# A change to a kernel

A Trainium2 kernel in raw Bass. Each change is traced through the code before it is run; then its result is given, and at the end why.

## The inputs

From the reference program:

~~~python
D_MODEL = 1024
BATCH = 1
SEQ = 512
DEPTH = 2
GRID_W = 64
CTX_LEN = 256
N_MIXERS = 2
N_A_LAYERS = (DEPTH + N_MIXERS - 1) // N_MIXERS
N_B_LAYERS = DEPTH // N_MIXERS
D_RNN = D_MODEL
CONV_W = 4
LRU_BLOCKS = 8
LRU_BLOCK = D_RNN // LRU_BLOCKS
LRU_C = 8.0
MLA_HEADS = 16
QK_NOPE = 64
QK_ROPE = 32
QK_DIM = QK_NOPE + QK_ROPE
V_DIM = 64
Q_LORA = 384
KV_LORA = 256
ROPE_FREQS = QK_ROPE // 4
ROPE_BASE = 10000.0
Q_BLOCK = 128
ATTN_SCALE = QK_DIM ** -0.5
N_EXPERTS = 16
D_EXPERT = 1024
CAPACITY_FACTOR = 2
EPS = 1e-6
kernel_name = "hybrid_rglru_mla_ecmoe_dit"
_drawn_inputs = setup_inputs
def setup_inputs(seed: int = 0) -> dict:
    key = jax.random.key(seed)
    ks = jax.random.split(key, 32)
    f32 = jnp.float32
    nrm = lambda k, shape, s: jax.random.normal(k, shape, f32) * s
    a0 = jax.random.uniform(ks[12], (N_A_LAYERS, 2, D_RNN), f32, 0.9, 0.999)
    return {
        "x": nrm(ks[0], (BATCH, SEQ, D_MODEL), 1.0),
        "c": nrm(ks[1], (BATCH, D_MODEL), 1.0),
        "ctx": nrm(ks[2], (BATCH, CTX_LEN, D_MODEL), 1.0),
        "c_ctx": nrm(ks[3], (D_MODEL,), 1.0),
        "ada_w": nrm(ks[4], (DEPTH, D_MODEL, 6 * D_MODEL), 0.5 * D_MODEL ** -0.5),
        "ada_b": nrm(ks[5], (DEPTH, 6 * D_MODEL), 0.01),
        "norm_mix": 1.0 + nrm(ks[6], (DEPTH, D_MODEL), 0.01),
        "norm_ffn": 1.0 + nrm(ks[7], (DEPTH, D_MODEL), 0.01),
        "norm_final": 1.0 + nrm(ks[8], (D_MODEL,), 0.01),
        "lru_w_in": nrm(ks[9], (N_A_LAYERS, D_MODEL, 2 * D_RNN), D_MODEL ** -0.5),
        "lru_conv_w": nrm(ks[10], (N_A_LAYERS, CONV_W, D_RNN), CONV_W ** -0.5),
        "lru_conv_b": nrm(ks[11], (N_A_LAYERS, D_RNN), 0.01),
        "lru_gate_w": nrm(ks[13], (N_A_LAYERS, 2, 2, LRU_BLOCKS, LRU_BLOCK, LRU_BLOCK), LRU_BLOCK ** -0.5),
        "lru_gate_b": nrm(ks[14], (N_A_LAYERS, 2, 2, D_RNN), 0.01),
        "lru_lambda": jnp.log(a0) - jnp.log1p(-a0),
        "lru_w_out": nrm(ks[15], (N_A_LAYERS, D_RNN, D_MODEL), D_RNN ** -0.5),
        "mla_w_in": nrm(ks[16], (N_B_LAYERS, D_MODEL, Q_LORA + KV_LORA + QK_ROPE), D_MODEL ** -0.5),
        "mla_q_norm": 1.0 + nrm(ks[17], (N_B_LAYERS, Q_LORA), 0.01),
        "mla_kv_norm": 1.0 + nrm(ks[18], (N_B_LAYERS, KV_LORA), 0.01),
        "mla_w_uq": nrm(ks[19], (N_B_LAYERS, Q_LORA, MLA_HEADS * QK_DIM), Q_LORA ** -0.5),
        "mla_w_ukv": nrm(ks[20], (N_B_LAYERS, KV_LORA, MLA_HEADS * (QK_NOPE + V_DIM)), KV_LORA ** -0.5),
        "mla_w_o": nrm(ks[21], (N_B_LAYERS, MLA_HEADS * V_DIM, D_MODEL), (MLA_HEADS * V_DIM) ** -0.5),
        "moe_router": nrm(ks[22], (DEPTH, D_MODEL, N_EXPERTS), D_MODEL ** -0.5),
        "moe_w_up": nrm(ks[23], (DEPTH, N_EXPERTS, D_MODEL, 2 * D_EXPERT), D_MODEL ** -0.5),
        "moe_w_down": nrm(ks[24], (DEPTH, N_EXPERTS, D_EXPERT, D_MODEL), D_EXPERT ** -0.5),
    }
def setup_inputs(seed=0):
    import zlib
    import numpy as np
    out = dict(_drawn_inputs(seed))
    spreads = {}
    factors = {'ctx': 2.748,
     'ada_b': 3.467,
     'norm_mix': 8.0,
     'norm_ffn': 8.0,
     'norm_final': 36.629,
     'lru_conv_b': 5.348,
     'lru_gate_b': 8.0,
     'mla_q_norm': 22.359,
     'mla_kv_norm': 24.216}
    for name, (base, spread) in spreads.items():
        noise = np.random.default_rng([zlib.crc32(name.encode()), seed]).standard_normal(out[name].shape)
        drawn = base * np.exp(spread * noise) if base else spread * noise
        out[name] = __import__('jax').numpy.asarray(drawn.astype(out[name].dtype))
    for name, factor in factors.items():
        out[name] = (out[name] * factor).astype(out[name].dtype)
    return out
~~~

## The kernel

This version passes the check below. Parts that the changes do not touch are left out, as marked.

~~~python
from contextlib import ExitStack
import numpy as np
import concourse.bass as bass
from concourse import mybir
ALU = mybir.AluOpType
ACT = mybir.ActivationFunctionType
F32 = mybir.dt.float32
F32R = mybir.dt.float32r
U32 = mybir.dt.uint32
AX_X = mybir.AxisListType.X
P = 128
RING = 8
BANK = 512
# ... lines 14 to 17 left out
class Chain:
    def __init__(self, eng, sem):
        self.eng, self.sem, self.n = eng, sem, 0
    def step(self, ins):
        self.n = self.n + 1
        ins.then_inc(self.sem, 1)
        self.eng.wait_ge(self.sem, self.n)
def build(nc, x, c, ctx, c_ctx, ada_w, ada_b, norm_mix, norm_ffn, norm_final, lru_w_in, lru_conv_w, lru_conv_b,
          lru_gate_w, lru_gate_b, lru_lambda, lru_w_out, mla_w_in, mla_q_norm, mla_kv_norm, mla_w_uq, mla_w_ukv,
          mla_w_o, moe_router, moe_w_up, moe_w_down, rope, out):
    TL, D = x.shape[1], x.shape[2]
    TC = ctx.shape[1]
    T = TL + TC
    KD = D // P
    TLT, TT = TL // P, T // P
    L, E = moe_router.shape[0], moe_router.shape[2]
    F = moe_w_down.shape[2]
    CAPL, CAPC = 2 * TL // E, 2 * TC // E
    CAP = [CAPL + CAPC, CAPL]
    FFT = [TT, TLT]
    QL, KVL = mla_q_norm.shape[1], mla_kv_norm.shape[1]
    ROPE = mla_w_in.shape[2] - QL - KVL
    H = 16
    NOPE = mla_w_uq.shape[2] // H - ROPE
    QK = NOPE + ROPE
    VD = mla_w_ukv.shape[2] // H - NOPE
    HG = 4
    NG = H // HG
    LAG = 3
    KQ, KKV = QL // P, KVL // P
# ... lines 48 to 57 left out
    NCH = 21
    EARLY = (14, 15, 16, 17, 18, 19, 20)
    chunks, slot_loads, slot_turns = [], [0] * NCH, [0] * NCH
    place = {}
    def chunk(name, slot):
        place[name] = (slot, slot_loads[slot] + 1, slot_turns[slot] + 1)
# ... lines 64 to 102 left out
        if name is not None and name not in place:
# ... lines 104 to 152 left out
    with ExitStack() as es:
        def sb(name, shape, dt=F32, st=es):
            return st.enter_context(nc.sbuf_tensor("sb_" + name, shape, dt))
        def sem(name):
            return es.enter_context(nc.semaphore(name))
        wide = es.enter_context(nc.psum_tensor("wide", [P, 4, BANK], F32))
        duo = es.enter_context(nc.psum_tensor("duo", [P, 2, BANK], F32))
# ... lines 160 to 200 left out
        st, (areaH, areaL, areaY, units, gmix, _) = phase(
            ("areaH", [P, 8, T], F32), ("areaL", [P, 8, T], F32), ("areaY", [P, 8, T], F32), ("units", [P, 13, T], F32),
            ("gmix", [P, 2, D], F32), ("keepw", [P, 2, D], F32))
        st.close()
        st, (hT_hi, hT_lo, _, _, w_hi0, w_lo0) = phase(
            ("hT_hi", [P, KD, T], F32R), ("hT_lo", [P, KD, T], F32R), ("keepY", [P, 8, T], F32), ("keepu", [P, 13, T], F32),
            ("w_hi0", [P, 2, KD, P], F32R), ("w_lo0", [P, 2, KD, P], F32R))
        st.close()
        st, (_, _, wo_a, Y_lo, _, wo_b, _, _, wo_c) = phase(
            ("out_x", [P, TT, D], F32), ("out_hT", [P, KD, 3 * P], F32), ("wo_a", [P, 3, D], F32R), ("Y_lo", [P, 8, T], F32R),
            ("out_xn", [P, TT, D], F32), ("wo_b", [P, 3, D], F32R), ("out_gap", [P, T], F32), ("out_gmix", [P, 2, D], F32),
            ("wo_c", [P, 2, D], F32R))
        st.close()
        st, (_, OT_hi, _, wo1_a, _, OT_lo, _, wo1_b) = phase(
            ("keep_x", [P, TLT, D], F32), ("OT_hi", [P, 2, KD, P], F32R), ("keep_gmix1", [P, D], F32), ("wo1_a", [P, 3, D], F32R),
            ("keep_rope", [P, P + 4 * TLT * FQ + 8 * HG * FQ], F32), ("OT_lo", [P, KD, TL], F32R), ("keep_xn3", [P, TLT - 1, D], F32),
            ("wo1_b", [P, 1, D], F32R))
# ... lines 218 to 220 left out
        st, (_, ckv_lo, cq_lo_b) = phase(("keep_xl", [P, TLT, D], F32), ("ckv_lo", [P, TT, KKV, P], F32R), ("cq_lo_b", [P, 4, P], F32R))
# ... lines 222 to 224 left out
        cqT, ckvT, _, ropes, rtmp = [sb(n, s, d, mla_keep) for n, s, d in (
# ... lines 226 to 233 left out
        sub, (OT, q_hi, q_lo, k_hi, k_lo, V, qtok, prob, PT, asum, uq_hi, kv_hi, cq_lo_a) = phase(
            ("OT", [P, KD, TL], F32), ("q_hi", [P, HG, TL], F32R), ("q_lo", [P, HG, TL], F32R),
            ("k_hi", [P, HG, T], F32R), ("k_lo", [P, HG, T], F32R),
            ("V", [P, TT, HG, VD], F32), ("qtok", [P, 2, HG, P], F32),
            ("prob", [P, LAG, T], F32), ("PT", [P, 2, 2, TT, P], F32), ("asum", [P, 3, 8], F32),
            ("uq_hi", [P, KQ, HG * QK], F32R), ("kv_hi", [P, KKV, 2, HG, VD], F32R), ("cq_lo_a", [P, 8, P], F32R))
        sub.close()
        sub, (_, xn3, hT3) = phase(("OTkeep", [P, KD, TL], F32), ("xn3", [P, TLT, D], F32), ("hT3", [P, KD, 3 * P], F32))
# ... lines 242 to 251 left out
        st, (_, gffn1) = phase(("keep_ring_x", [P, 9728 + (NCH - RING) * 2048], F32), ("gffn1", [P, D], F32))
        st.close()
        st, (_, ye1, ye_hi, pick, place_of, xg1, xT1, hid1) = phase(
            ("keep_x1", [P, TLT, D], F32), ("ye1", [P, D], F32), ("ye_hi", [P, D], F32R), ("pick", [P, TL], F32R),
            ("place_of", [P, TL], F32), ("xg1", [P, D], F32), ("xT1", [P, KD, P], F32), ("hid1", [P, BANK], F32))
        st.close()
        st, (_, nf) = phase(("keep_xg1", [P, 7 * D], F32), ("nf", [P, D], F32))
        st.close()
        st, (_, ye_lo) = phase(("keep_x1l", [P, TLT, D], F32), ("ye_lo", [P, D], F32R))
# ... lines 261 to 266 left out
        used = [sem(f"used{s}") for s in range(NCH)]
        s_const, s_parA, s_parB, s_router = [sem(n) for n in ("s_const", "s_parA", "s_parB", "s_router")]
# ... lines 269 to 275 left out
        s_hhi, s_hlo, s_whi, s_wlo = [sem(n) for n in ("s_hhi", "s_hlo", "s_whi", "s_wlo")]
# ... lines 277 to 301 left out
        s_mz, s_mzs, s_cqn, s_cqtr, s_cqT, s_qhi, s_khi = [sem(n) for n in (
            "s_mz", "s_mzs", "s_cqn", "s_cqtr", "s_cqT", "s_qhi", "s_khi")]
        s_q, s_qtok, s_qtr, s_qT, s_kv, s_krt, s_krl, s_kT = [sem(n) for n in (
            "s_q", "s_qtok", "s_qtr", "s_qT", "s_kv", "s_krt", "s_krl", "s_kT")]
        s_S, s_max, s_exp, s_pn, s_ptr, s_PTd, s_PTa, s_av, s_OT, s_rs = [sem(n) for n in (
            "s_S", "s_max", "s_exp", "s_pn", "s_ptr", "s_PTd", "s_PTa", "s_av", "s_OT", "s_rs")]
        s_krr, s_vp, s_V = sem("s_krr"), sem("s_vp"), sem("s_V")
        s_fin, s_out = sem("s_fin"), sem("s_out")
        s_dve, s_act = sem("s_dve"), sem("s_act")
        s_dloop = sem("s_dloop")
# ... lines 312 to 338 left out
        def out_w(lay, k):
            name = ("w_o" if lay else "lru_out", k // 2)
            half = slice((k % 2) * D, (k % 2 + 1) * D)
# ... lines 342 to 353 left out
        def key_job(j):
            part, pair = divmod(j, 2)
# ... lines 356 to 359 left out
        GW0, GW = 4 * KD, KQ + KKV
# ... lines 361 to 368 left out
        def turn_angles(eng, dst, src, n, t, done=None):
            x1 = src.rearrange("p n (a h f) -> p n a h f", a=2, h=2)[:, :, :, 0, :]
            x2 = src.rearrange("p n (a h f) -> p n a h f", a=2, h=2)[:, :, :, 1, :]
            o1 = dst.rearrange("p n (a h f) -> p n a h f", a=2, h=2)[:, :, :, 0, :]
            o2 = dst.rearrange("p n (a h f) -> p n a h f", a=2, h=2)[:, :, :, 1, :]
            cos, sin = [ropes[:, t, i, :].rearrange("p (a f) -> p a f", a=2).unsqueeze(1).to_broadcast([P, n, 2, FQ]) for i in range(2)]
            tmp = [rtmp[:, j, 0:n * 2 * FQ].rearrange("p (n a f) -> p n a f", n=n, a=2) for j in range(4)]
            for j, (a_, b_) in enumerate(((x1, cos), (x2, sin), (x1, sin), (x2, cos))):
                ins = eng.tensor_tensor(tmp[j], a_, b_, ALU.mult)
                if done:
                    ins.then_inc(done, 1)
            return ins, [(o1, tmp[0], tmp[1], ALU.subtract), (o2, tmp[2], tmp[3], ALU.add)]
        def mla_lhs(t):
            tile = slice(t * P, (t + 1) * P)
            return hT2[:, :, tile], hT2_hi[:, t, :].rearrange("p (k n) -> p k n", k=KD), hT2_lo[:, :, tile]
        MLA_W0, MLA_L0 = 3 * KD, KD + TT
        def cq_lo(k, t):
            at = t * KQ + k
            return cq_lo_a[:, at, :] if at < 8 else cq_lo_b[:, at - 8, :]
        def uq_w(g, k):
            slot, cols_ = place["uq", k][0], slice(g * HG * QK, (g + 1) * HG * QK)
            return ring[:, slot, cols_], uq_hi[:, k, :], ring_r[:, slot, cols_]
        def kv_w(g, k, part):
            cols_ = slice(g * BANK, (g + 1) * BANK)
            slot = place["ukv", k][0]
            at = slice(NOPE * part, NOPE * part + NOPE)
            w = ring[:, slot, cols_].rearrange("p (h n) -> p h n", h=HG)[:, :, at]
            if part == 1:
                return w, kv_hi[:, k, 1, :, :], ring_r[:, slot, cols_].rearrange("p (h n) -> p h n", h=HG)[:, :, at]
            return w, kv_hi[:, k, 0, :, :], (k_wlo0, k_wlo1)[k][:].rearrange("p (h n) -> p h n", h=HG)
        def mod_bank(i):
            return duo[:, 1, :] if i <= 3 else wide[:, 1, :] if i == 4 else wide[:, 3, :]
        def in_banks(p):
# ... lines 402 to 407 stand in the diff
            return turned[:, 0, :], turned[:, 1, :], duo[:, 0, :]
        def unit(u):
            (pair, t), hh = divmod(u // 2, TLT), u % 2
            return 2 * pair + hh, t, pair, hh
        def in_weights(p):
            return ring_at(in_name(p)).rearrange("p (k n) -> p k n", k=KD)[:, :, (blocks[p][1] % 2) * P:(blocks[p][1] % 2 + 1) * P]
        def seg(a, i):
            return a[:, 0:TL] if i == 0 else a[:, TL:T]
        block = es.enter_context(nc.Block())
        @block.sync
        def _(sp):
# ... lines 419 to 427 left out
            def load(name, slot, before):
                if before >= 1:
                    sp.wait_ge(used[slot], before)
# ... lines 431 to 505 left out
        def _(pe):
            mm = nc.tensor.matmul
# ... lines 508 to 518 left out
            def ada_chunk(i, k, *owed):
# ... lines 520 to 529 left out
                ins.then_inc(used[place[("ada", i, k)][0]], 1)
# ... lines 531 to 550 left out
            pe.wait_ge(s_parB, 96)
# ... lines 552 to 571 left out
            def first_blocks(last):
                done = [last]
                for k in range(KD):
                    pe.wait_ge(s_hlo, k + 1)
                    for p in range(2):
                        if k == 0:
                            pe.wait_ge(s_wlo, p + 1)
# ... lines 579 to 581 left out
            def in_project(p, *done):
# ... lines 583 to 588 left out
                pe.wait_ge(s_wlo, p + 1)
# ... lines 590 to 592 left out
            def gates(n, d):
# ... lines 594 to 607 left out
                mm(i_lat, w[:, KD + n, :], seg(xc, 0), start=True, stop=True).then_inc(s_gmm, 1)
# ... lines 609 to 627 left out
            def out_project(lay, s, names):
                n_t = FFT[lay]
                pe.wait_ge(s_router, 16 * L)
                def first_two():
# ... lines 632 to 644 left out
                    for t in range(2):
                        for k in range(KD):
                            if t == 0:
                                pe.wait_ge(s_wlo, W0[lay] + k + 1)
# ... lines 649 to 652 left out
                def product(t, k0, k1):
# ... lines 654 to 658 left out
                    for k in range(k0, k1):
                        _, w_hi, w_lo = out_w(lay, k)
# ... lines 661 to 664 left out
                        if t == n_t - 1 and k % 2 and k < KD - 1:
                            ins.then_inc(used[place[names[k // 2]][0]], 1)
# ... lines 667 to 678 left out
                def turn_logits(t):
# ... lines 680 to 682 left out
                    turn(duo[:, 1, 0:P], logit_parts[:]).then_inc(s_logt, 1)
# ... lines 684 to 690 left out
                else:
                    pe.wait_ge(s_OT, 2 * NG + 2)
# ... lines 693 to 748 left out
            def experts(lay):
# ... lines 750 to 760 left out
                def add_rows(p, t, halves=(0, 1)):
                    if t == 0 and halves[0] == 0:
                        pe.wait_ge(s_ylo, p + 1)
                    for n in halves:
# ... lines 765 to 767 left out
                        half = slice(n * BANK, (n + 1) * BANK)
                        mm(wide[:, 2 + n, :], pick[:, t * P:(t + 1) * P], ye_hi[:, half], start=True, stop=False)
                        mm(wide[:, 2 + n, :], pick[:, t * P:(t + 1) * P], ye_lo[:, half], start=False, stop=True).then_inc(s_acc, 1)
                def up(e, first):
# ... lines 772 to 775 left out
                    for group in range(0, KD, KD):
                        for k in range(group, group + KD):
# ... lines 778 to 784 left out
                            if lay == 1:
                                ins.then_inc(used[place["up", lay, e, k][0]], 1)
# ... lines 787 to 789 left out
                        if lay == 0:
                            for k in range(group, group + KD):
# ... lines 792 to 795 left out
                                ins.then_inc(used[place["up", lay, e, k][0]], 1)
# ... lines 797 to 815 left out
                def down(e):
# ... lines 817 to 822 left out
                    for h in range(2):
                        for c in (2 * h, 2 * h + 1):
# ... lines 825 to 830 left out
                            if lay == 1:
                                ins.then_inc(used[place["down", lay, e, c][0]], 1)
                                if e >= 2 and e % 2 == 0 and e < E - 2:
                                    add_rows(e // 2 - 1, c)
                    if lay == 0:
                        for c in range(4):
# ... lines 837 to 842 left out
                            ins.then_inc(used[place["down", lay, e, c][0]], 1)
# ... lines 844 to 862 left out
                if lay == 1:
                    add_last_rows()
            pe.wait_ge(s_sig, 2 * KD)
            idle_products(duo[:, 0, :], 20)
            out_project(0, 1, [("lru_out", j) for j in range(4)])
            turn_choice(0)
            experts(0)
            for k in range(KD):
# ... lines 871 to 876 stand in the diff
            idle_products(duo[:, 0, :], 7)
            for step in range(TT + 1):
                if step < TT:
                    t = step
                    if t >= 2:
                        pe.wait_ge(s_cqn, t - 1)
                    else:
                        pe.wait_ge(s_ye[0], E + 1)
# ... lines 885 to 888 left out
                    for k in range(KD):
                        if t == 0:
                            pe.wait_ge(s_wlo, MLA_W0 + k + 1)
                        _, w_hi, w_lo = mla_w(k)
                        for i, (lhs, w) in enumerate(((lhs_hi, w_hi), (lhs_lo, w_hi), (lhs_hi, w_lo))):
                            edge = dict(start=k == 0 and i == 0, stop=k == KD - 1 and i == 2)
                            if t < TLT:
                                mm(wide[:, b, 0:QL], lhs[:, k, :], w[:, 0:QL], **edge)
                            ins = mm(wide[:, b + 1, 0:MZ - QL], lhs[:, k, :], w[:, QL:MZ], **edge)
                        if t == TT - 1 and k in (2, 5):
                            ins.then_inc(used[place[("mla_in", k // 3)][0]], 1)
# ... lines 900 to 902 left out
                if step >= 1:
                    t = step - 1
                    pe.wait_ge(s_cqn, t + 1)
                    if step == TT - 2:
                        idle_products(wide[:, 2, :], 10)
                    if t >= 1:
                        pe.wait_ge(s_cqT, t)
                    for k in range(KQ if t < TLT else 0):
                        turn(duo[:, 0, k * P:(k + 1) * P], cqn[:, t % 2, k * P:(k + 1) * P])
                    for k in range(KKV):
                        ins = turn(duo[:, 1, k * P:(k + 1) * P], cqn[:, t % 2, QL + k * P:QL + (k + 1) * P])
# ... lines 914 to 923 stand in the diff
                    pe.wait_ge(*((s_kT, g * 4 + (j + 1)) if j else (s_OT, g * 2 + 2)))
                    if j == 0:
                        pe.wait_ge(s_wlo, GW0 + GW * (g + 1))
                    pair, cols_, n = key_job(j)
                    out = duo[:, 1, 0:n]
                    for k in range(KKV):
                        w_hi = kv_hi[:, k, 0, 2 * pair:2 * pair + 2, :].rearrange("p h n -> p (h n)")
                        w_lo = (k_wlo0, k_wlo1)[k][:, 2 * pair * NOPE:(2 * pair + 2) * NOPE]
                        c_hi, c_lo = ckvT[:, k, cols_], ckv_lo[:, cols_.start // P:cols_.stop // P, k, :]
                        ins = mm(out, w_hi, c_hi, start=k == 0, stop=False)
                        if g == NG - 1 and j == TLT - 2 and k == 0:
                            ins.then_inc(used[place["uq", KQ - 1][0]], 1)
                        mm(out, w_lo, c_hi, start=False, stop=False)
                        ins = mm(out.rearrange("p (t n) -> p t n", n=P), w_hi, c_lo, start=False, stop=k == KKV - 1)
                    ins.then_inc(s_kv, 1)
                def v_project(t):
                    if t == 3:
                        pe.wait_ge(s_kT, g * 4 + 5)
                    if t >= 4:
                        pe.wait_ge(s_V, g * 6 + (t - 1))
                    out = v_bank(t).rearrange("p (h n) -> p h n", h=HG)
                    for k in range(KKV):
                        _, w_hi, w_lo = kv_w(g, k, 1)
                        c_hi, c_lo = ckvT[:, k, t * P:(t + 1) * P], ckv_lo[:, t, k, :]
                        for i, (c, w) in enumerate(((c_hi, w_hi), (c_lo, w_hi), (c_hi, w_lo))):
                            ins = mm(out, c, w, start=k == 0 and i == 0, stop=k == KKV - 1 and i == 2)
# ... lines 950 to 971 stand in the diff
                    if t >= 2:
                        pe.wait_ge(s_qT, g * 4 + t)
# ... lines 974 to 984 stand in the diff
                    turn_queries(t)
                v_project(1)
                k_project(TLT - 1)
                pe.wait_ge(s_krl, 3)
                def scores(u):
                    h, t, _, _ = unit(u)
                    if h == 0:
                        pe.wait_ge(s_qT, g * 4 + (t + 2))
                    if u == 0:
                        pe.wait_ge(s_kT, g * 4 + 4)
                    if u == 1:
                        pe.wait_ge(s_V, g * 6 + 2)
                    if u == 2 * TLT:
                        pe.wait_ge(s_krl, 4)
                    pe.wait_ge(s_exp, g * 16 + (u + 1))
                    b = 2 * (u % 2)
                    for n, (q, k_) in enumerate(((q_hi, k_hi), (q_hi, k_lo), (q_lo, k_hi))):
                        q, edge = q[:, h, t * P:(t + 1) * P], dict(start=n == 0, stop=n == 2)
                        ins = mm(wide[:, b, :], q, k_[:, h, 0:TL], **edge)
                        if g == NG - 1 and u == TT - 2 and n == 0:
                            ins.then_inc(used[place["ukv", KKV - 1][0]], 1)
                        ins = mm(wide[:, b + 1, 0:TC], q, k_[:, h, TL:T], **edge)
                    ins.then_inc(s_S, 1)
                def turn_probs(u):
                    pe.wait_ge(s_pn, g * 16 + (u + 1))
                    pe.wait_ge(s_PTa, g * 16 + (u + 1))
# ... lines 1011 to 1013 left out
                    pe.wait_ge(s_PTd, g * 16 + (u + 1))
# ... lines 1015 to 1017 left out
                def values(w):
                    pe.wait_ge(s_PTa, g * 16 + (2 * w + 3))
                    pe.wait_ge(s_PTd, g * 16 + (2 * w + 3))
                    if w == 0:
                        pe.wait_ge(s_V, g * 6 + 6)
                    _, t, pair, _ = unit(2 * w)
# ... lines 1024 to 1047 left out
        def _(act):
# ... lines 1049 to 1073 left out
            def plain(t):
                act.wait_ge(s_xtr, 2 * t + 1)
                fn(areaL[:, 0:4, t * P:(t + 1) * P], turned[:, 0, :].rearrange("p (k n) -> p k n", k=4), ACT.Copy).then_inc(s_hTa, 1)
# ... lines 1077 to 1081 left out
            def in_hi(p):
# ... lines 1083 to 1086 left out
                fn(w_hi0[:, p % 2], in_weights(p), ACT.Copy).then_inc(s_whi, 1)
# ... lines 1088 to 1153 left out
            def out_weights_hi(lay, *ks):
                for k in ks:
# ... lines 1156 to 1158 left out
                    if lay and 3 <= k < 7:
                        j = (k - 3) // 2
                        act.wait_ge(used[WO_SLOTS[j]], place["uq", 1 + j][2])
                    fn(hi, w, ACT.Copy).then_inc(s_whi, 1)
            def out_lhs_hi(lay, t):
# ... lines 1164 to 1166 left out
                fn(hi, x_, ACT.Copy).then_inc(s_hhi, 1)
# ... lines 1168 to 1170 left out
            def norm_and_logits(lay):
# ... lines 1172 to 1179 left out
                for t in range(2):
                    x_, hi, _ = out_lhs(lay, t)
                    fn(hi[:, EARLY_K[lay]:KD, :], x_[:, EARLY_K[lay]:KD, :], ACT.Copy).then_inc(s_hhi, 1)
                out_weights_hi(lay, *range(early_w, KD))
                def logits_out(t):
# ... lines 1185 to 1187 left out
                    fn(logit_parts[:], duo[:, 0, 0:P], ACT.Copy).then_inc(s_logc, 1)
# ... lines 1189 to 1219 left out
            def experts(lay):
                M = CAP[lay]
                done = lay * E
                def silu(e):
                    slot, _, n = place["up", lay, e, KD - 1]
                    act.wait_ge(used[slot], n)
# ... lines 1226 to 1229 left out
                def hidden(e):
# ... lines 1231 to 1234 left out
                    fn(hidnT[lay][:], banks[:, 0, :].rearrange("p (k m) -> p k m", k=4), ACT.Copy).then_inc(s_hidT, 1)
                def output_rows(e):
                    slot, _, n = place["down", lay, e, 3]
                    act.wait_ge(used[slot], n)
# ... lines 1239 to 1246 left out
                    fn(yd[CAPL:M, :], both[3 * CAPC:4 * CAPC, :], ACT.Copy).then_inc(s_yhi, 1)
                def rows_hi(p):
                    act.wait_ge(s_ye[1], 4 * p + 4)
                    fn(ye_hi[:], ye1[:], ACT.Copy).then_inc(s_yhi, 1)
# ... lines 1251 to 1273 left out
            for k in range(KD):
# ... lines 1275 to 1277 left out
                fn(hi, w, ACT.Copy).then_inc(s_whi, 1)
            def mla_rows(t):
# ... lines 1280 to 1283 left out
                fn(hi, h, ACT.Copy).then_inc(s_hhi, 1)
            def query_weights_hi(g, k):
# ... lines 1286 to 1288 left out
                else:
                    act.wait_ge(s_q, g * 4)
                w, hi, _ = uq_w(g, k)
                fn(hi, w, ACT.Copy).then_inc(s_whi, 1)
# ... lines 1293 to 1302 left out
            def latent_hi(t):
# ... lines 1304 to 1307 left out
                for k in range(KKV):
                    ins = fn(ckvT[:, k, tile], duo[:, 1, k * P:(k + 1) * P], ACT.Identity, scale=pB[:, B_KVN + k:B_KVN + k + 1])
# ... lines 1310 to 1314 left out
            for t in range(TT):
# ... lines 1316 to 1324 left out
                fn(mx[:, 3, t:t + 1], mx[:, 1, t:t + 1], ACT.Sqrt, bias=eps[:, 0:1], scale=1.0 / KVL).then_inc(s_mzs, 1)
                if t + 3 < TT:
                    squares(2, t + 3)
                if t + 2 < TT:
                    mla_rows(t + 2)
                if t >= 1:
                    latent_hi(t - 1)
                if 1 <= t <= KQ:
                    query_weights_hi(0, t - 1)
                if t == KQ + 1:
# ... lines 1335 to 1352 stand in the diff
                    fn(q_hi[:, :, t * P:(t + 1) * P], turned[:, t % 2, :].rearrange("p (h n) -> p h n", h=HG),
                       ACT.Copy, scale=SCALE).then_inc(s_qhi, 1)
                    if t + 1 < TLT:
                        query_front(g, t + 1)
                    pair, cols_, n = key_job(t)
                    act.wait_ge(s_kv, g * 4 + (t + 1))
# ... lines 1359 to 1364 stand in the diff
                        rows_ = slice(NOPE, P) if h == 0 else slice(0, NOPE)
                        ins = fn(k_lo[rows_, 2 + h, :], k_lo[rows_, h, :].bitcast(F32), ACT.Copy)
                    ins.then_inc(s_krl, 1)
                for u in range(HG * TLT + LAG):
                    if u >= LAG:
                        w, hh = divmod(u - LAG, 2)
                        act.wait_ge(s_ptr, g * 32 + (2 * (u - LAG) + 1))
                        if hh == 0 and w >= 2:
                            act.wait_ge(s_av, g * 8 + (w - 1))
                        fn(PT[:, w % 2, hh, 0:4, :], turned[:, 0, :].rearrange("p (k n) -> p k n", k=4),
                           ACT.Copy).then_inc(s_PTa, 1)
                    if u < HG * TLT:
# ... lines 1377 to 1380 left out
                        fn(prob[:, u % LAG, :], wide[:, b:b + 2, :].rearrange("p a n -> p (a n)")[:, 0:T], ACT.Exp,
                           bias=asum[:, 0, u % 4:u % 4 + 1], accum_out=asum[:, 1, u % 4:u % 4 + 1]).then_inc(s_exp, 1)
                    if g < NG - 1 and 5 <= u < 5 + KQ:
                        query_weights_hi(g + 1, u - 5)
                    if g < NG - 1 and 5 + KQ <= u < 5 + KQ + KKV:
                        key_value_weights_hi(g + 1, u - 5 - KQ)
                if g < NG - 1:
# ... lines 1388 to 1406 left out
        def _(dve):
# ... lines 1408 to 1410 left out
            def mark(s_, n):
                v.memset(marks[:, marked[0]:marked[0] + 1], 1.0).then_inc(s_, n)
                marked[0] += 1
# ... lines 1414 to 1425 left out
            def ada_read(i):
                name = ("ada", i, KD - 1)
                dve.wait_ge(used[place[name][0]], place[name][2])
# ... lines 1429 to 1469 left out
            e_, s_, s2, acc = lam[:, 1, :], lam[:, 5, :], lam[:, 6, :], lam[:, 7, :]
# ... lines 1471 to 1483 left out
            def in_lo(p):
                dve.wait_ge(s_whi, p + 1)
                v.tensor_tensor(w_lo0[:, p % 2], in_weights(p), w_hi0[:, p % 2].bitcast(F32), ALU.subtract).then_inc(s_wlo, 1)
# ... lines 1487 to 1551 left out
            def out_weights_lo(lay, *ks):
                for k in ks:
                    w, hi, lo = out_w(lay, k)
                    dve.wait_ge(s_whi, W0[lay] + k + 1)
                    v.tensor_tensor(lo, w, hi.bitcast(F32), ALU.subtract).then_inc(s_wlo, 1)
# ... lines 1557 to 1578 left out
            def added(i, t, n, bank):
                half = slice(n * BANK, (n + 1) * BANK)
                dve.wait_ge(s_acc, i + 1)
                v.tensor_tensor(x_b[:, t, half], x_b[:, t, half], wide[:, bank, :], ALU.add).then_inc(s_added, 1)
# ... lines 1583 to 1655 left out
            def experts(lay):
# ... lines 1657 to 1680 left out
                def output_rows(e):
# ... lines 1682 to 1684 left out
                    dve.wait_ge(used[slot], n)
                    if lay == 1:
                        own = slice(e % 2 * CAPL, (e % 2 + 1) * CAPL)
                        for n in (1, 0):
                            src, half = slice(n * CAPL, (n + 1) * CAPL), slice(n * BANK, (n + 1) * BANK)
# ... lines 1690 to 1802 left out
            for k in range(KD):
                w, hi, lo = mla_w(k)
                dve.wait_ge(s_whi, MLA_W0 + k + 1)
                v.tensor_tensor(lo, w, hi.bitcast(F32), ALU.subtract).then_inc(s_wlo, 1)
# ... lines 1807 to 1811 left out
            def query_weights_lo(g, k):
                dve.wait_ge(s_whi, GW0 + GW * g + k + 1)
                w, hi, lo = uq_w(g, k)
                v.tensor_tensor(lo, w, hi.bitcast(F32), ALU.subtract).then_inc(s_wlo, 1)
            def key_value_weights_lo(g, k):
                dve.wait_ge(s_whi, GW0 + GW * g + KQ + k + 1)
                for part in range(2):
                    w, hi, lo = kv_w(g, k, part)
                    ins = v.tensor_tensor(lo, w, hi.bitcast(F32), ALU.subtract)
                ins.then_inc(s_wlo, 1)
            for t in range(3):
# ... lines 1823 to 1828 stand in the diff
                    b = 2 * (t % 2)
                    dve.wait_ge(s_mzs, t + 1)
                    if t:
                        dve.wait_ge(s_cqn, t)
                    if t < TLT:
                        v.reciprocal(lam[:, 4, t:t + 1], mx[:, 2, t:t + 1])
                    chain.step(v.reciprocal(lam[:, 5, t:t + 1], mx[:, 3, t:t + 1]))
                    if t < TLT:
                        v.tensor_scalar(cqn[:, t % 2, 0:QL], wide[:, b, 0:QL], lam[:, 4, t:t + 1], None, ALU.mult)
                    v.tensor_scalar(cqn[:, t % 2, QL:QL + KVL], wide[:, b + 1, 0:KVL], lam[:, 5, t:t + 1], None, ALU.mult)
                    kr = wide[:, b + 1, KVL:KVL + ROPE]
                    if t < TLT:
                        if t >= 2:
                            dve.wait_ge(s_krr, 7 * (t - 1) + 1)
                        v.tensor_copy(kraw[:, t % 2, :], kr).then_inc(s_cqn, 1)
                    else:
                        if t == TLT:
                            dve.wait_ge(s_krr, 1)
                        v.tensor_copy(krope[:, t, :].rearrange("p (a n) -> p a n", a=2)[:, :, 0:ROPE],
                                      kr.unsqueeze(1).to_broadcast([P, 2, ROPE])).then_inc(s_cqn, 1)
# ... lines 1849 to 1852 left out
                if step >= 1:
                    t = step - 1
                    dve.wait_ge(s_qhi, t + 1)
                    tile = slice(t * P, (t + 1) * P)
                    for k in range(KQ if t < TLT else 0):
                        v.scalar_tensor_tensor(cq_lo(k, t), duo[:, 0, k * P:(k + 1) * P], pB[:, B_QN + k:B_QN + k + 1],
                                               cqT[:, k, tile].bitcast(F32), ALU.mult, ALU.subtract)
                    for k in range(KKV):
                        ins = v.scalar_tensor_tensor(ckv_lo[:, t, k, :], duo[:, 1, k * P:(k + 1) * P], pB[:, B_KVN + k:B_KVN + k + 1],
                                                     ckvT[:, k, tile].bitcast(F32), ALU.mult, ALU.subtract)
# ... lines 1863 to 1893 stand in the diff
                def k_rest(j):
                    pair, cols_, n = key_job(j)
                    for h in range(2):
                        rows_ = slice(h * NOPE, (h + 1) * NOPE)
                        dve.wait_ge(s_khi, g * 8 + (2 * j + h + 1))
                        ins = v.tensor_tensor(k_lo[rows_, 2 * pair + h, cols_], duo[rows_, 1, 0:n],
                                              k_hi[rows_, 2 * pair + h, cols_].bitcast(F32), ALU.subtract)
                    ins.then_inc(s_kT, 1)
                def q_rest(t):
                    cols_ = slice(t * P, (t + 1) * P)
                    dve.wait_ge(s_qhi, TT + g * 4 + (t + 1))
                    v.scalar_tensor_tensor(q_lo[:, :, cols_], turned[:, t % 2, :].rearrange("p (h n) -> p h n", h=HG), SCALE,
                                           q_hi[:, :, cols_].bitcast(F32), ALU.mult, ALU.subtract).then_inc(s_qT, 1)
                def turned_rest(h):
                    rows_ = slice(NOPE, P) if h == 0 else slice(0, NOPE)
# ... lines 1909 to 1922 stand in the diff
                k_rest(TLT - 1)
                U = HG * TLT
                def pair_out(pair):
                    dve.wait_ge(s_av, g * 8 + (4 * pair + 4))
                    v.tensor_copy(OT[:, g * 2 + pair:g * 2 + pair + 1, :], duo[:, pair:pair + 1, :]).then_inc(s_OT, 1)
                for u in range(U + LAG):
                    if 1 <= u <= U:
                        dve.wait_ge(s_exp, g * 16 + (u + 2))
                        c_ = (u - 1) % 4
                        v.reciprocal(asum[:, 2, c_:c_ + 1], asum[:, 1, c_:c_ + 1]).then_inc(s_rs, 1)
                    if u < U:
                        b = 2 * (u % 2)
                        dve.wait_ge(s_S, g * 16 + (u + 1))
                        v.tensor_reduce(asum[:, 0, u % 4:u % 4 + 1], wide[:, b:b + 2, :].rearrange("p a n -> p (a n)")[:, 0:T],
# ... lines 1937 to 1939 left out
                    if u >= LAG:
# ... lines 1941 to 1944 left out
                        v.tensor_copy(PT[:, w % 2, hh, 4:TT, :],
                                      turned[:, 1, 0:2 * P].rearrange("p (k n) -> p k n", k=2)).then_inc(s_PTd, 1)
# ... lines 1947 to 1976 left out
        def _(pool):
# ... lines 1978 to 2007 left out
            ):
                pool.dma_start(dst, src).then_inc(s_parB, 16)
# ... lines 2010 to 2022 left out
            for v_ in range(2):
                pool.dma_start(gmix[:, v_, :], mods[0, v_:v_ + 1, 2 * D:3 * D].to_broadcast([P, D])).then_inc(s_bcast[0], 16)
# ... lines 2025 to 2039 left out
            def experts(lay):
# ... lines 2041 to 2043 left out
                def gains():
                    for v_, lo, hi in ((0, 0, CAPL), (1, CAPL, M)):
                        pool.dma_start(gffn[lo:hi, :], mods[0, v_:v_ + 1, 5 * D:6 * D].to_broadcast([hi - lo, D])).then_inc(s_scat, 16)
                if lay == 1:
                    pool.dma_start(gffn1[:], mods[1, 0:1, 5 * D:6 * D].to_broadcast([P, D])).then_inc(s_bcast[0], 16)
# ... lines 2049 to 2051 left out
                if lay == 1:
# ... lines 2053 to 2058 left out
                    pool.dma_start(nf[:], norm_final.rearrange("(a d) -> a d", a=1).to_broadcast([P, D])).then_inc(s_bcast[1], 16)
# ... lines 2060 to 2081 left out
            pool.dma_start(gmix1[:], mods[1, 0:1, 2 * D:3 * D].to_broadcast([P, D])).then_inc(s_bcast[1], 16)
            pool.dma_start(ropes[:], rope.rearrange("(t p) i f -> p t i f", p=P)).then_inc(s_parB, 16)
            g_.memset(krope[:], 0.0).then_inc(s_krr, 1)
            pool.wait_ge(s_parB, 112)
            for t in range(TLT):
                pool.wait_ge(s_cqn, t + 1)
                if t >= 1:
                    pool.wait_ge(s_krr, 7 * t + 1)
                _, rest = turn_angles(g_, krope[:, t:t + 1, 0:ROPE], kraw[:, t % 2:t % 2 + 1, :], 1, t, s_krr)
                pool.wait_ge(s_krr, 7 * t + 5)
                for o, a_, b_, op in rest:
                    g_.tensor_tensor(o, a_, b_, op).then_inc(s_krr, 1)
                pool.wait_ge(s_krr, 7 * t + 7)
                g_.tensor_copy(krope[:, t, NOPE:NOPE + ROPE], krope[:, t, 0:ROPE]).then_inc(s_krr, 1)
# ... lines 2096 to 2125 left out
~~~

## The check

Each version is built for the chip and then run in the instruction-level simulator with its race detector on. The run must end, and the outputs must be finite and agree with the reference within bounds. A version can fail by a data race, a semaphore race, a deadlock, NaN or inf, wrong values, a read of memory that it has not written, or a refusal by the build. The simulator fills memory that was never written with NaN and refuses most reads of bytes that still belong to an earlier tile.

## Change 1, to the kernel above

~~~diff
--- before.py
+++ after.py
@@ -402,6 +402,8 @@
             if p == 2 * KD - 1:
                 return turned[:, 0, :], turned[:, 1, 0:TC]
             return wide[:, 2 * (p % 2), :], wide[:, 2 * (p % 2) + 1, 0:TC]
+        def q_bank(g, t):
+            return (wide[:, 2, :] if g == 0 and t == 0 else duo[:, 0, :])[:, 0:HG * QK]
         def gate_banks(u):
             if u == 2 * KD - 1:
                 return wide[:, 2, :], wide[:, 3, :], wide[:, 0, :]
@@ -871,6 +873,25 @@
                 ada_chunk(5, k)
             turn_mods(5)
             idle_products(duo[:, 0, :], 48)
+            def q_project(g, t, ks=range(KQ)):
+                if ks[0] == 0:
+                    if g == 0 and t < 2:
+                        pe.wait_ge(s_wlo, GW0 + KQ)
+                    else:
+                        pe.wait_ge(*((s_qtok, g * 4 + (t + 2)) if t else (s_OT, g * 2 + 1)))
+                        if t:
+                            pe.wait_ge(s_mzs, TT + g * 4 + t)
+                        else:
+                            pe.wait_ge(s_wlo, GW0 + GW * g + KQ)
+                for k in ks:
+                    _, w_hi, w_lo = uq_w(g, k)
+                    c_hi, c_lo = cqT[:, k, t * P:(t + 1) * P], cq_lo(k, t)
+                    for i, (c, w) in enumerate(((c_hi, w_hi), (c_lo, w_hi), (c_hi, w_lo))):
+                        ins = mm(q_bank(g, t), c, w, start=k == 0 and i == 0, stop=k == KQ - 1 and i == 2)
+                    if g == NG - 1 and t == TLT - 1 and k < KQ - 1:
+                        ins.then_inc(used[place["uq", k][0]], 1)
+                if ks[-1] == KQ - 1:
+                    ins.then_inc(s_q, 1)
             turn_tile(2, 0)
             idle_products(duo[:, 0, :], 5)
             turn_tile(2, 1)
@@ -914,10 +935,13 @@
                         if step == TT and k == 0:
                             ins.then_inc(used[place[("mla_in", 2)][0]], 1)
                     ins.then_inc(s_cqtr, 1)
+                    if step == TT - 1:
+                        q_project(0, 0)
             pe.wait_ge(s_krr, 7 * TLT + 1)
             for t in range(TT):
                 ins = turn(wide[:, t // 4, t % 4 * P:(t % 4 + 1) * P], krope[:, t, :])
             ins.then_inc(s_krt, 1)
+            q_project(0, 1)
             pe.wait_ge(s_cqT, TT)
             for g in range(NG):
                 def k_project(j):
@@ -950,22 +974,6 @@
                         if g == NG - 1 and t == TT - 1 and k < KKV - 1:
                             ins.then_inc(used[place["ukv", k][0]], 1)
                     ins.then_inc(s_vp, 1)
-                def q_project(g, t, ks=range(KQ)):
-                    if ks[0] == 0:
-                        pe.wait_ge(*((s_qtok, g * 4 + (t + 2)) if t else (s_OT, g * 2 + 1)))
-                        if t:
-                            pe.wait_ge(s_mzs, TT + g * 4 + t)
-                        else:
-                            pe.wait_ge(s_wlo, GW0 + GW * g + KQ)
-                    for k in ks:
-                        _, w_hi, w_lo = uq_w(g, k)
-                        c_hi, c_lo = cqT[:, k, t * P:(t + 1) * P], cq_lo(k, t)
-                        for i, (c, w) in enumerate(((c_hi, w_hi), (c_lo, w_hi), (c_hi, w_lo))):
-                            ins = mm(duo[:, 0, 0:HG * QK], c, w, start=k == 0 and i == 0, stop=k == KQ - 1 and i == 2)
-                        if g == NG - 1 and t == TLT - 1 and k < KQ - 1:
-                            ins.then_inc(used[place["uq", k][0]], 1)
-                    if ks[-1] == KQ - 1:
-                        ins.then_inc(s_q, 1)
                 def turn_queries(t):
                     pe.wait_ge(s_qtok, g * 4 + (t + 3))
                     pe.wait_ge(s_mzs, TT + g * 4 + (t + 1))
@@ -974,11 +982,10 @@
                     for h in range(HG):
                         ins = turn(turned[:, t % 2, h * P:(h + 1) * P], qtok[:, t % 2, h, :])
                     ins.then_inc(s_qtr, 1)
-                if g == 0:
-                    q_project(0, 0)
                 turn_queries(0)
                 for t in range(1, TLT):
-                    q_project(g, t)
+                    if g or t > 1:
+                        q_project(g, t)
                     k_project(t - 1)
                     if t == TLT - 1:
                         v_project(0)
@@ -1335,18 +1342,18 @@
                     for k in range(KKV):
                         key_value_weights_hi(0, k)
             latent_hi(TT - 1)
-            act.wait_ge(s_krt, 1)
-            rope_rows = wide[:, 0:2, :].rearrange("p a n -> p (a n)")[:, 0:T]
-            for h in range(2):
+            def rope_keys(h):
+                act.wait_ge(s_krt, 1)
+                rope_rows = wide[:, 0:2, :].rearrange("p a n -> p (a n)")[:, 0:T]
                 rows_ = slice(NOPE, P) if h == 0 else slice(0, NOPE)
-                ins = fn(k_hi[rows_, h:HG:2, :], rope_rows[rows_].unsqueeze(1).to_broadcast([NOPE, 2, T]), ACT.Copy)
-            ins.then_inc(s_krl, 1)
+                return fn(k_hi[rows_, h:HG:2, :], rope_rows[rows_].unsqueeze(1).to_broadcast([NOPE, 2, T]), ACT.Copy)
             def query_front(g, t):
                 act.wait_ge(s_dloop, g * 4 + (t + 1))
-                q4 = duo[:, 0, 0:HG * QK].rearrange("p (h n) -> p h n", h=HG)
+                q4 = q_bank(g, t).rearrange("p (h n) -> p h n", h=HG)
                 q_tok = qtok[:, t % 2, :, :].rearrange("p h n -> p (h n)").rearrange("p (a b n) -> p a b n", a=2, b=4)
                 fn(q_tok[:, :, 0:4:3, :], q4[:, :, 0:NOPE].rearrange("p (a b) n -> p a b n", a=2), ACT.Copy).then_inc(s_mzs, 1)
             query_front(0, 0)
+            rope_keys(0)
             for g in range(NG):
                 for t in range(TLT):
                     act.wait_ge(s_qtr, g * 4 + (t + 1))
@@ -1359,6 +1366,8 @@
                     for h in range(2):
                         rows_ = slice(h * NOPE, (h + 1) * NOPE)
                         fn(k_hi[rows_, 2 * pair + h, cols_], duo[rows_, 1, 0:n], ACT.Copy).then_inc(s_khi, 1)
+                    if g == 0 and t == 0:
+                        rope_keys(1).then_inc(s_krl, 1)
                 if g == 0:
                     act.wait_ge(s_krl, 3)
                     for h in range(2):
@@ -1823,6 +1832,22 @@
                 normed_tile(2, t)
                 if t >= 1:
                     mla_rows(t - 1)
+            loop_chain = Chain(dve, s_dloop)
+            def q_tile(g, t):
+                dve.wait_ge(s_q, g * 4 + (t + 1))
+                dve.wait_ge(s_qtok, g * 4 + (t + 2))
+                if t >= 2:
+                    dve.wait_ge(s_qtr, g * 4 + (t - 1))
+                q4 = q_bank(g, t).rearrange("p (h n) -> p h n", h=HG)
+                q_tok = qtok[:, t % 2, :, :].rearrange("p h n -> p (h n)").rearrange("p (a b n) -> p a b n", a=2, b=4)
+                ins, rest = turn_angles(v, q4[:, :, NOPE:QK], q4[:, :, NOPE:QK], HG, t)
+                loop_chain.step(ins)
+                for o, (_, a_, b_, op) in enumerate(rest):
+                    for pair in range(2):
+                        heads = slice(2 * pair, 2 * pair + 2)
+                        half = q_tok[:, pair, 1:3, 0:ROPE].rearrange("p b (a h f) -> p b a h f", a=2, h=2)[:, :, :, o, :]
+                        ins = v.tensor_tensor(half, a_[:, heads], b_[:, heads], op)
+                ins.then_inc(s_qtok, 1)
             for step in range(TT + 1):
                 if step < TT:
                     t = step
@@ -1863,31 +1888,19 @@
                     ins.then_inc(s_cqT, 1)
                 if 2 <= step < 2 + KQ:
                     query_weights_lo(0, step - 2)
-                if step == 2 + KQ:
+                if step == TT - 1:
+                    dve.wait_ge(s_parB, 112)
+                    v.memset(qtok[:].rearrange("p a h n -> p (a h n)").rearrange("p (a b n) -> p a b n", a=4, b=4)[:, :, 1:3, ROPE:NOPE], 0.0)
+                    mark(s_qtok, 2)
+                    dve.wait_ge(s_krr, 7 * TLT + 1)
+                    q_tile(0, 0)
+                if step == TT:
                     for k in range(KKV):
                         key_value_weights_lo(0, k)
             dve.wait_ge(s_cqT, TT)
-            dve.wait_ge(s_parB, 112)
-            v.memset(qtok[:].rearrange("p a h n -> p (a h n)").rearrange("p (a b n) -> p a b n", a=4, b=4)[:, :, 1:3, ROPE:NOPE], 0.0)
-            for s_, n in ((s_qtok, 2), (s_qT, 1), (s_kT, 1), (s_exp, 2), (s_PTa, 1), (s_PTd, 1), (s_OT, 2)):
+            for s_, n in ((s_qT, 1), (s_kT, 1), (s_exp, 2), (s_PTa, 1), (s_PTd, 1), (s_OT, 2)):
                 mark(s_, n)
-            loop_chain = Chain(dve, s_dloop)
             for g in range(NG):
-                def q_tile(g, t):
-                    dve.wait_ge(s_q, g * 4 + (t + 1))
-                    dve.wait_ge(s_qtok, g * 4 + (t + 2))
-                    if t >= 2:
-                        dve.wait_ge(s_qtr, g * 4 + (t - 1))
-                    q4 = duo[:, 0, 0:HG * QK].rearrange("p (h n) -> p h n", h=HG)
-                    q_tok = qtok[:, t % 2, :, :].rearrange("p h n -> p (h n)").rearrange("p (a b n) -> p a b n", a=2, b=4)
-                    ins, rest = turn_angles(v, q4[:, :, NOPE:QK], q4[:, :, NOPE:QK], HG, t)
-                    loop_chain.step(ins)
-                    for o, (_, a_, b_, op) in enumerate(rest):
-                        for pair in range(2):
-                            heads = slice(2 * pair, 2 * pair + 2)
-                            half = q_tok[:, pair, 1:3, 0:ROPE].rearrange("p b (a h f) -> p b a h f", a=2, h=2)[:, :, :, o, :]
-                            ins = v.tensor_tensor(half, a_[:, heads], b_[:, heads], op)
-                    ins.then_inc(s_qtok, 1)
                 def v_tile(t):
                     dve.wait_ge(s_vp, g * 6 + (t + 1))
                     v.tensor_copy(V[:, t, :, :], v_bank(t).rearrange("p (h n) -> p h n", h=HG)).then_inc(s_V, 1)
@@ -1909,14 +1922,12 @@
                     dve.wait_ge(s_krl, h + 1)
                     v.tensor_tensor(k_lo[rows_, h, :], wide[rows_, 0:2, :].rearrange("p a n -> p (a n)")[:, 0:T],
                                     k_hi[rows_, h, :].bitcast(F32), ALU.subtract).then_inc(s_krl, 1)
-                if g == 0:
-                    q_tile(0, 0)
                 for t in range(1, TLT):
                     q_tile(g, t)
                     q_rest(t - 1)
                     k_rest(t - 1)
-                    if g == 0 and t < 3:
-                        turned_rest(t - 1)
+                    if g == 0 and t >= 2:
+                        turned_rest(t - 2)
                 v_tile(0)
                 v_tile(1)
                 q_rest(TLT - 1)
~~~

### Trace

1. Hunks in order.
   - Helper `q_bank(g, t)`: `wide` bank 2 for (0,0), else `duo` bank 0, columns 0:384.
   - PE: `q_project` hoisted; for g=0, t<2 it waits only on `s_wlo`.
   - PE: `q_project(0, 0)` is called at the end of step TT-1=5, and `q_project(0, 1)` after the krope turns.
   - PE: the old definition and the group-0 calls for t=0 and 1 are dropped.
   - ACT: `rope_keys(h)` is split. h=0 follows `query_front(0, 0)`; h=1 follows the first key tile and carries `s_krl`.
   - DVE: `q_tile` and `loop_chain` are hoisted. The qtok memset, the `s_qtok` mark and `q_tile(0, 0)` move to step 5, and the key/value low parts to step 6.
   - DVE: `turned_rest` is shifted to t=2 and t=3.

2. Constants: TLT=4, TT=6, KQ=3, KKV=2, KD=8, GW0=32, GW=5, HG*QK=384. A product of 384 fp32 is 1536 bytes, inside one 2 KiB bank. The operands are those of the old product, so they stay legal.

3. Is `wide` bank 2 free for `q_project(0, 0)`? The input projection uses b=2*(t%2). Tile 3 writes banks 2 and 3. Tile 5 has t>=TLT, so it writes only bank 3. At step 5 PE has passed `pe.wait_ge(s_cqn, t - 1)` with value 4. DVE's fourth `s_cqn` comes after its reads of bank 2 for tile 3, and those follow `s_mzs` 4 from ACT. `idle_products(wide[:, 2, :], 10)` runs at step 4 on PE, after `s_cqn` 4. The Trainium skill on TensorE says matmuls complete in program order, and `start=True` opens the new group. The bank is free.

4. Are the operands written? PE waits for `s_wlo` 35. DVE emits 33, 34 and 35 at steps 2, 3 and 4 through `query_weights_lo(0, step - 2)`. cq_lo for tile 0 was written at DVE step 1 and for tile 1 at step 2, each after the `s_qhi` wait that covers the hi part from ACT. Both precede count 35. Moving the key/value low parts to step 6 puts counts 36 and 37 later, so they cannot stand in for 35.

5. `q_project(0, 1)` writes `duo` bank 0. Its last turn was tile 3's at step 4, since tiles 4 and 5 turn only the two KV blocks into bank 1. Its readers are ACT's `latent_hi(3)` and DVE's step 4, which ends with `s_cqT` 4. PE at step 6 has waited for `s_cqT` 5, so both readers are done. ACT's `latent_hi(5)` may run at the same time, but on `duo` bank 1. No collision. Dropping the `s_OT` and `s_qtok` waits for this call costs nothing: its bank differs from tile 0's.

6. Does DVE stall at step 5 in a cycle? It emits `s_cqn` 6 and `s_cqT` 5 first, then waits for parB 112, `s_krr` 29 and `s_q` 1.
   - Pool needs only `s_cqn` 1..4 and parB 112, and reaches 1+7*4=29.
   - PE's first `s_q` needs `s_wlo` 35, from DVE step 4, and the step-5 turns, which need `s_cqn` 5 and `s_cqT` 4.
   - ACT reaches `latent_hi(5)` after `s_cqtr` 6 from PE step 6, which needs only `s_cqn` 6 and `s_cqT` 5.
   
   All of these are emitted before the stall, so no loop exists.

7. `rtmp` is shared by Pool and DVE. Could DVE overwrite Pool's temporaries? The new `dve.wait_ge(s_krr, 7 * TLT + 1)` stands before `q_tile(0, 0)`, and 29 is Pool's last increment. `ropes` is covered by parB 112.

8. `q_tile(0, 0)` waits for `s_qtok` 2, given by the mark after the memset on the same engine. `turn_angles` reads bank 2; the step raises `s_dloop` to 1, and only then does ACT's `query_front(0, 0)` read bank 2. The DVE and ACT reads are ordered. The later DVE instructions read `rtmp`. ACT writes qtok blocks 0 and 3 and DVE writes 1 and 2, so they do not overlap. The q count then runs 3, 4, 5, 6 as before, and `s_mzs` reaches 7 after ACT's six.

9. Does the earlier qtok memset strike live bytes of the previous phase? At step 5 DVE has passed `s_mzs` 6, so PE has finished the tile-5 projection and the hT2 parts are no longer read. Still live are `cqn`, `krope`, `kraw` and the latent parts. The placement of `cqn` and `krope` is in left-out lines (226 to 233). Within its phase, qtok begins at 16+8+8+12+12+6=62 KiB and ends at 66. Three hT2 tensors of 24 KiB each would be a natural tenant there, but this is not printed. It remains a risk.

10. krope turns write `wide` banks 0 and 1. Earlier readers, tile 4's in banks 0 and 1, end by `s_cqn` 5. ACT's `rope_keys(0)` waits for `s_krt` 1. PE reaches `s_krt` without needing ACT beyond `latent_hi(4)`, because `s_cqT` 5 is the last count it needs there. `query_front(0, 0)` ahead of it needs only `s_dloop` 1.

11. `s_krl`: `rope_keys(1)` gives 1 after ACT's strict FIFO has also run `rope_keys(0)`. `turned_rest(0)` at DVE t=2 waits for 1 and gives 2; `turned_rest(1)` at t=3 waits for 2 and gives 3. Is ACT still reading banks 0 and 1 then? No, both copies precede count 1. ACT waits for 3 only after its four key tiles; the last of these needs `s_kv` 4, hence `s_kT` 4 from `k_rest(2)`, which DVE issues just before `turned_rest(1)`. DVE does not need ACT's count 4 before `turned_rest(1)`. The order holds.

12. Do later writers reach banks 0 and 1 before the shifted `turned_rest(1)`? Scores of u=0 use these banks, and PE has `pe.wait_ge(s_krl, 3)` before them. `v_bank` is left out. The waits suggest tiles 0 and 1 in `wide` 2 and 3, since scores u=1 waits for `s_V` 2 while u=0 waits for none. For bank 2 the reads of q tile 0 are closed by `turn_queries(0)`, which waits for `s_qtok` 3 and `s_mzs` 7.

13. `rope_keys` rows against the first key tile: head 0 keeps rows 64..127 for rope and takes 0..63 from the key tile; head 1 the reverse. Disjoint. `q_project(0, 2)` waits for `s_qtok` 4 and `s_mzs` 8, so both readers of tile 1 in `duo` 0 are done. `k_project(0)` waits for `s_OT` 2 and `s_wlo` 37, given after DVE step 6. Calls for g>0 keep their old branches, and the hoisted closures take g as an argument.

14. Weighing: no printed line leaves an access unordered or a wait unmet. The riskiest new access is the early product into `wide` bank 2, closed by `pe.wait_ge(s_cqn, t - 1)` at value 4; next comes the early qtok memset, closed for hT2 by `dve.wait_ge(s_mzs, t + 1)` at 6, with the placement of `cqn` unseen. The forecast is a pass.

Verdict before the run: it passes the check (chance of passing: 82 in 100).

### Result

The version passed the check. It also gave the right result on a Trainium2 chip.

## Why change 1 passed

A near version failed with a data race:

~~~text
RaceCondition: Single-core race (core 0)
WRITE(sb_rtmp) without proper synchronization with prior op READ(sb_rtmp) which is Pool instruction #122, but this WRITE is only synchronized with Pool instructions through #110.
Prior Instruction I-13546 :  PL TensorTensor wait:S[s_krr]>=26 out=[dt.float32@sb_krope_set+384:[[768, 128], [16, 2], [1, 8]]] in=[dt.float32@sb_rtmp_set:[[256, 128], [1, 16]], dt.float32@sb_rtmp_set+64:[[256, 128], [1, 16]]] op=AluOpType.subtract  update:S[s_krr]++1
[cut]
~~~

From that version to this one:

~~~diff
--- before.py
+++ after.py
@@ -1893,4 +1893,5 @@
                     v.memset(qtok[:].rearrange("p a h n -> p (a h n)").rearrange("p (a b n) -> p a b n", a=4, b=4)[:, :, 1:3, ROPE:NOPE], 0.0)
                     mark(s_qtok, 2)
+                    dve.wait_ge(s_krr, 7 * TLT + 1)
                     q_tile(0, 0)
                 if step == TT:
~~~

The tightest place is `rtmp`, the scratch that Pool's `turn_angles` for the key rope and DVE's `turn_angles` in `q_tile` share. In the kernel before the change, PE passed `pe.wait_ge(s_krr, 7 * TLT + 1)` before its first `q_project(0, 0)`. DVE's wait on `s_q` therefore carried Pool's completion with it. The change issues that product at `step == TT - 1`, ahead of PE's wait, so `s_q` 1 no longer says anything about Pool's last tile.

`dve.wait_ge(s_krr, 7 * TLT + 1)` before `q_tile(0, 0)` restores the order. The count is 1 for the memset plus 4 × 7 = 29, Pool's last increment.

The near version lacks only this line. Its message names a write of `sb_rtmp` against Pool #122, a subtract that waits for `s_krr` 26. That is 7·3 + 5, so it belongs to Pool's last tile and its increment makes 27. The message does not print the writer; it is likely the first DVE multiply of `q_tile(0, 0)`. The reported cover through #110 fits DVE's highest earlier wait on `s_krr`, `7 * (t - 1) + 1` = 15 at t = 3, twelve increments before 27.

The deciding rule comes from the code and the message: both engines use the same scratch, and a wait must cover Pool's last read. The passing version ran correctly on a Trainium2 chip. The near version on a chip: not run.

The trace in hindsight. The forecast was right. Step 7 decided it: it asked whether DVE could overwrite Pool's temporaries and closed the question with the wait for 29, the one line the near version lacks. Step 14 ranked other accesses as riskier and left `rtmp` out.

Step 10 is false in "tile 4's in banks 0 and 1". Tile 4 has t >= TLT, so its projection writes only bank 1; the last projection into bank 0 was tile 2's. Step 5 is false in naming `s_OT` among the waits dropped for `q_project(0, 1)`: for t = 1 the old code waited for `s_qtok` 3 and `s_mzs` 7, and only the t = 0 call waited for `s_OT`.

Step 9 left the placement of `cqn` and the hT2 tensors open, and step 12 inferred the banks of `v_bank`. Both rested on left-out lines. The pass shows no fault from either, though it does not print the addresses or banks.

To carry over. When a product is issued ahead of a semaphore wait on its own engine, check what its consumers on other engines had inherited from that wait. Include scratch buffers they share with a third engine, as `rtmp` is shared by Pool and DVE here.
